# Two hybrid blocks of attention, gating and recurrence over 512 tokens

A Trainium2 kernel in Tile, and a series of changes to it. Each change is traced through the code, then its result is given.

Operands are split into a high and a low F32R part by `split`, and matmuls add three products (`PASSES`) in PSUM. A main generator runs the projections while side generators run attention, norms and the recurrence. `run` interleaves them by the keys that `post` sets and `when` waits for. `Plan` records the instructions that have outputs, each with its data edges (`preds`), its slot edges (`after_of`) and the first-access order of each tag (`begun`). `order()` then simulates the engines, and its lists become manual edges on every engine but the tensor engine, which keeps code order through `_queue`. Tile adds its own data, bank and slot edges, so the kernel can be built only if both sets of edges agree.

## The inputs

The reference program's inputs, by name, type and shape:

~~~text
x: float32 [1, 512, 2048]
meta_tokens: float32 [16, 2048]
pre_norm_g: float32 [1, 2048]
w_in: float32 [1, 2048, 6656]
q_norm_g: float32 [1, 128]
k_norm_g: float32 [1, 128]
lambda_q1: float32 [1, 64]
lambda_k1: float32 [1, 64]
lambda_q2: float32 [1, 64]
lambda_k2: float32 [1, 64]
subln_g: float32 [1, 128]
w_out: float32 [1, 2048, 2048]
post_norm_g: float32 [1, 2048]
norm_gain_2: float32 [1, 2048]
w_in_2: float32 [1, 2048, 6144]
q_norm_gain_2: float32 [1, 128]
k_norm_gain_2: float32 [1, 128]
conv_w_2: float32 [1, 4, 1024]
conv_b_2: float32 [1, 1024]
lru_w_a_2: float32 [1, 8, 128, 128]
lru_b_a_2: float32 [1, 1024]
lru_w_x_2: float32 [1, 8, 128, 128]
lru_b_x_2: float32 [1, 1024]
lru_lambda_2: float32 [1, 1024]
w_out_2: float32 [1, 2048, 2048]
~~~

## The kernel

This version passes the check below. Parts that the changes do not touch are left out, as marked.

~~~python
import math
from contextlib import ExitStack, contextmanager
import concourse.bass as bass
import concourse.tile as tile
from concourse import mybir
from concourse.masks import make_identity
from concourse._compat import with_exitstack
F32 = mybir.dt.float32
F32R = mybir.dt.float32r
I32 = mybir.dt.int32
AF = mybir.ActivationFunctionType
ALU = mybir.AluOpType
AX = mybir.AxisListType
P = 128
D = 2048
KT = D // P
NTOK = 512
NT = NTOK // P
NM = 16
L = NM + NTOK
HL = L // 2
EPS = 1e-6
LAMBDA_INIT = 0.8 - 0.6 * math.exp(-0.3 * 0)
PAR_COLS = {}
def _par_layout():
    off = 0
    for name, n in (("g1", KT), ("g2", KT), ("subg", 1), ("gq2", 1), ("gk2", 1), ("cw", 32), ("cb", 8),
                    ("ba", 8), ("bx", 8), ("lam", 8)):
        PAR_COLS[name] = (off, n)
        off += n
    return off
NPAR = _par_layout()
SEVEN_COLS = {}
KS = 6
NCL = KT - 2 * KS
# ... lines 36 to 64 left out
UNITS = _units()
UIDX = {k: i for i, k in enumerate(UNITS)}
QK_LAST = (0, 2, 3, 1)
def _pairs():
    pairs = [(("GA", i), ("GA", i + 1)) for i in range(0, 8, 2)] + [(("GB", i), ("GB", i + 1)) for i in range(0, 8, 2)]
    for h in range(0, 8, 2):
        pairs += [(("QB", h), ("KB", h)), (("VB", h), ("VB", h + 1)), (("QB", h + 1), ("KB", h + 1))]
    return pairs
PAIRS = _pairs()
def _sequence():
    seq = [("VA", 0)] + [("QA0", kg) for kg in range(4)] + [("QA1", kg) for kg in range(4)] + [("VA", 1)]
    seq += [("O1", n, kg) for n in range(2) for kg in range(3)] + [("O1", 1, 3), ("O1", 0, 3)]
    seq += [("O1", n, kg) for _ in range(2) for n in (2, 3) for kg in range(4)]
    seq += [("XL", b) for _ in range(2) for b in range(8)]
    seq += [("GL", b) for b in range(8)] + [("GS", b) for b in range(8)]
    for c in range(4):
        if c % 2 == 0:
            seq += [("v", c // 2, kg) for kg in range(4)]
        seq += [("qk", c, kg) for kg in (QK_LAST if c == 3 else range(4))]
    seq += [("O2", n, kg) for n in range(4) for kg in (0, 2, 3)] + [("O2", n, 1) for n in range(4)]
    return [(("KA", i), h) for h in range(2) for i in range(2)] + [(u, h) for u in seq for h in range(2)]
class Plan:
    HOP = 40.0
    LEAD, SETTLED = 8000.0, 60000.0
    TABLES = ({"Tanh", "Exp", "Square", "Identity", "Copy"}, {"Exp", "Ln", "Abs", "Square", "Identity", "Copy"},
              {"Sqrt", "Square", "Identity", "Copy"})
    def __init__(self):
        self.ins, self.engine, self.cost, self.busy, self.func, self.preds = [], [], [], [], [], []
        self.nbytes = []
        self.parts, self.users, self.after_of, self.history = {}, {}, {}, {}
        self.turn_of, self.opened, self.newest, self.begun = {}, {}, {}, []
        self.behind, self.names = None, {}
    def own(self, ap, tag, bufs, following=()):
        h = self.history.setdefault(tag, [])
        self.turn_of[ap.name] = tag
        h.append(ap.name)
        before = list(following)
        if len(h) > bufs:
            before.append(h[-1 - bufs])
        self.after_of[ap.name] = before
        self.users[ap.name] = []
        return ap
    def _span(self, ap):
        if str(ap.space) == bass.MemoryType.PSUM:
            return ((0, 1),)
        dims = list(ap.ap)
        lo = ap.offset
        if str(ap.space) != bass.MemoryType.DRAM:
            lo %= dims[0][0]
            dims = dims[1:]
        hi, outer = lo + 1, []
        for step, n in sorted(dims):
            if step < 0:
                lo += step * (n - 1)
            elif step <= hi - lo or n == 1:
                hi += step * (n - 1)
            else:
                outer.append((step, n))
        spans = [(lo, hi)]
        for step, n in outer:
            if n * len(spans) > 16:
                spans = [(spans[0][0], spans[-1][1] + step * (n - 1))]
            else:
                spans = [(a + step * k, b + step * k) for k in range(n) for a, b in spans]
        return tuple(spans)
    def _costs(self, ins, e, op, n, width):
        if e == "PE":
            t = max(107.0, 4.4 + 0.4464 * n) if "float32r" in width else max(28.0, 0.8 * n)
            return t + 60.0, t
        if e == "DVE":
            t = 150.0 + (2.08 if op == "TensorTensorScan" else 1.05) * n
            return t, t - 70.0
        if e == "Activation":
            t = 200.0 + 0.85 * n + (190.0 if len(ins.outs) > 1 else 0.0)
            return t, t - 80.0
        t = {"TensorTensor": 400.0 + 2.6 * n, "TensorScalarPtr": 200.0 + 3.0 * n}.get(op, 400.0)
        return t, t
    def __call__(self, ins):
        op, e = type(ins).__name__[4:], str(ins.engine).split(".")[-1]
        aps = [[o.bass_ap for o in group if hasattr(o, "bass_ap")] for group in (ins.outs, ins.ins)]
        if not type(ins).__name__.startswith("Inst") or (not aps[0] and op != "LoadActFuncSet"):
            return
        i = len(self.ins)
        preds, begun = set(), set()
        if self.behind is not None and str(self.behind.engine) == str(ins.engine):
            preds.add(self.behind.name)
        preds = {self.names[p] for p in preds} if preds else set()
        pe = e == "PE"
        for writes, group in ((False, aps[1]), (True, aps[0])):
            for ap in group:
                name = ap.name
                if name.startswith("in_") or name.startswith("out_"):
                    continue
                for t in self.after_of.pop(name, ()):
                    preds.update(self.users.get(t, ()))
                if name in self.turn_of:
                    tag = self.turn_of.pop(name)
                    if tag in self.newest:
                        begun.add(self.newest[tag])
                    self.newest[tag] = self.opened[name] = i
                elif name in self.opened:
                    begun.add(self.opened[name])
                if name in self.users:
                    self.users[name].append(i)
                span = self._span(ap)
                w = writes or str(ap.space) == bass.MemoryType.PSUM
                parts = self.parts.setdefault(name, {})
                lo, hi = span[0][0], span[-1][1]
                for key in [k for k in parts if k[0][0] < hi and lo < k[-1][1]]:
                    if not any(a < d and c < b for a, b in key for c, d in span):
                        continue
                    writer, readers = parts[key]
                    if writer is not None:
                        preds.add(writer)
                    if w:
                        preds.update(readers.values())
                        if key == span or (len(span) == 1 and lo <= key[0][0] and key[-1][1] <= hi):
                            del parts[key]
                if w:
                    parts[span] = [i, {}]
                else:
                    parts.setdefault(span, [None, {}])[1]["PE" if pe else i] = i
        preds.discard(i)
        if pe:
            preds = {j for j in preds if self.engine[j] != "PE"}
            begun = {j for j in begun if self.engine[j] != "PE"}
        self.begun.append(begun - preds - {i})
        n = max([ap.free_size() for g in aps for ap in g] or [1])
        self.nbytes.append(0)
        if op == "DMACopy":
            nb = 4
            for _, k in aps[0][0].ap:
                nb *= k
            self.nbytes[-1] = nb
            cost, busy = (1300.0 + nb / 260.0, 60.0) if e == "SP" else (3300.0 + nb / 220.0, 870.0)
        elif op == "LoadActFuncSet":
            cost = busy = 1283.0
        else:
            if op == "TensorScalarPtr" and getattr(ins, "is_tensor_tensor_scan", False):
                op = "TensorTensorScan"
            if pe:
                n = aps[0][0].free_size()
            cost, busy = self._costs(ins, e, op, n, str(aps[1][0].dtype) if aps[1] else "")
        self.ins.append(ins)
        self.names[ins.name] = i
        self.engine.append(e)
        self.cost.append(cost)
        self.busy.append(busy)
        self.func.append(str(getattr(ins, "func", "")).split(".")[-1] if op == "Activation" else op)
        self.preds.append(preds)
    def order(self):
        N = len(self.ins)
        succs = [[] for _ in range(N)]
        for i, p in enumerate(self.preds):
            for j in p:
                succs[j].append(i)
        heirs = [[] for _ in range(N)]
        for i, p in enumerate(self.begun):
            for j in p:
                heirs[j].append(i)
        t, due = 0.0, [math.inf] * N
        for i in range(N):
            if self.engine[i] == "PE":
                due[i] = t
                t += self.busy[i]
        for i in range(N - 1, -1, -1):
            if self.engine[i] != "PE":
                due[i] = min([due[j] for j in succs[i]] + [t]) - self.cost[i] - self.HOP
                due[i] = min([due[i]] + [due[j] for j in heirs[i]])
        left = [len(p) + len(b) for p, b in zip(self.preds, self.begun)]
        at = [0.0] * N
        clock = {e: 0.0 for e in self.engine}
        ready = {e: [] for e in clock}
        pe = [i for i in range(N) if self.engine[i] == "PE"]
        pe_next, table, pipe = 0, [1], 0.0
        done = {e: [] for e in clock}
        for i in range(N):
            if not left[i]:
                ready[self.engine[i]].append(i)
        count = 0
        self.start, self.fin, self.due = [0.0] * N, [0.0] * N, due
        def wanted(i):
            now = due[pe[min(pe_next, len(pe) - 1)]]
            return not self.nbytes[i] or now > self.SETTLED or due[i] - self.LEAD <= now
        eager = False
        while count < N:
            best = None
            for e, r in ready.items():
                if e == "PE":
                    if pe_next == len(pe) or left[pe[pe_next]]:
                        continue
                    i = pe[pe_next]
                    s = max(clock[e], at[i])
                else:
                    r = [i for i in r if eager or wanted(i)]
                    if not r:
                        continue
                    s = max(clock[e], min(at[i] for i in r))
                if best is None or s < best[0]:
                    best = (s, e)
            if best is None:
                eager = True
                continue
            s, e = best
            if e == "PE":
                i = pe[pe_next]
                pe_next += 1
            else:
                def rank(i):
                    other = e == "Activation" and self.ins[i] and self.switch(i, table[0])
                    return due[i] + (4000.0 if other else 0.0)
                i = min((i for i in ready[e] if at[i] <= s and (eager or wanted(i))), key=rank)
                eager = False
                ready[e].remove(i)
            if e == "Activation":
                if self.func[i] == "LoadActFuncSet":
                    table[0] = None
                elif self.switch(i, table[0]):
                    s += 1283.0 if table[0] is not None else 0.0
                    table[0] = next(k for k, fs in enumerate(self.TABLES) if self.func[i] in fs)
            self.start[i] = s
            clock[e] = s + self.busy[i]
            end = s + self.cost[i]
            if self.nbytes[i]:
                lat = 1300.0 if e == "SP" else 2400.0
                pipe = max(clock[e] + lat / 2, pipe) + self.nbytes[i] * (1.0 if e == "SP" else 1.2) / 260.0
                end = pipe + lat / 2
            self.fin[i] = end
            done[e].append(i)
            count += 1
            for j, when in [(j, end + self.HOP) for j in succs[i]] + [(j, s) for j in heirs[i]]:
                left[j] -= 1
                at[j] = max(at[j], when)
                if not left[j] and self.engine[j] != "PE":
                    ready[self.engine[j]].append(j)
        self.end = clock
        return done
    def switch(self, i, table):
        f = self.func[i]
        return f in ("Tanh", "Exp", "Square", "Identity", "Abs", "Ln", "Sqrt") and (
            table is None or f not in self.TABLES[table])
@with_exitstack
def hybrid_two_block_kernel(ctx: ExitStack, tc: tile.TileContext, wp, wq, wc, xT, xtok, par, lvec, cst, rg, pg, lruw, out):
# ... lines 308 to 313 left out
    def issue_after(ins):
        plan.behind = ins
        with tc.issue_after(ins):
            yield
        plan.behind = None
    sb = ctx.enter_context(tc.tile_pool(name="sb", bufs=1))
    psj = ctx.enter_context(tc.tile_pool(name="psj", bufs=4, space=bass.MemoryType.PSUM))
    ps1 = ctx.enter_context(tc.tile_pool(name="ps1", bufs=1, space=bass.MemoryType.PSUM))
    dram = ctx.enter_context(tc.tile_pool(name="dram", bufs=1, space=bass.MemoryType.DRAM))
    def T(shape, tag, dt=F32, bufs=1):
        return plan.own(sb.tile(shape, dt, tag=tag, name=tag, bufs=bufs), tag, bufs)
    def small(n):
        return T([P, 16], "sm", F32, 16)[:, :n]
    def pjt():
        return plan.own(psj.tile([P, 512], F32, tag="pj", name="pj"), "pj", 4)
    def evac2(dst, ps):
        for c in range(2):
            act.copy(dst[:, c * HL : (c + 1) * HL], ps[c][:, :HL])
    pss_stack = ExitStack()
    pss_pool = [pss_stack.enter_context(tc.tile_pool(name="pss", bufs=1, space=bass.MemoryType.PSUM))]
    def pst():
        return plan.own(pss_pool[0].tile([P, 2, 512], F32, tag="pss", name="pss"), "pss", 1)
    def pst_banks():
        t = pss_pool[0].tile([P, 512], F32, tag="bank", name="bank", bufs=2)
        return plan.own(t, "bank", 2, plan.history["pss"][-1:])
    def ptt():
        return plan.own(ps1.tile([P, 4, P], F32, tag="ptt", name="ptt"), "ptt", 1)
    def pmt():
        return plan.own(ps1.tile([P, 512], F32, tag="pmt", name="pmt"), "pmt", 1)
    def et(n=L):
        return T([P, L], "e", F32, 6)[:, :n]
    def f(ap):
        return ap.bitcast(F32)
    def flat(ap):
        return ap.rearrange("p a b -> p (a b)")
    def halves(ap):
        return ap.rearrange("p (a b) -> p a b", a=2)
    def blocks(ap, n=P):
        return ap.rearrange("p (a b) -> p a b", b=n)
    def split(hi, lo, src):
        act.copy(hi, src)
        dve.tensor_tensor(lo, src, f(hi), ALU.subtract)
    def rsqrt(ss, n, inv):
        v, y, t = small(n), small(n), small(n)
# ... lines 358 to 366 left out
    order_only = mybir.DependencyInfo(mybir.DependencyClass.NoSync, mybir.DependencyReason.DATA)
    state = {"clock": 0.0, "last": None}
    ready = {"pss": 0.0, "ptt": 0.0, "pmt": 0.0, "pt": 0.0, "calm": 0.0}
    room = {"e": 3}
    def _queue(ins, cost):
        if state["last"] is not None:
            tc.add_manual_dep(ins, state["last"], order_only, reason="order on the tensor engine")
        state["last"] = ins.name
        state["clock"] += cost
    def mm(out, lhsT, rhs, start, stop):
        n = out.free_size()
        cost = max(107.0, n / 2.4) if rhs.dtype == F32R else max(110.0, n * 1.68)
        _queue(nc.tensor.matmul(out, lhsT, rhs, start=start, stop=stop).ins, cost)
    def tr(out, in_, identity):
        _queue(nc.tensor.transpose(out, in_, identity).ins, 110.0)
    HOP = 300.0
    def post(key, ns=0.0):
        ready[key] = state["clock"] + (ns + HOP if ns else 0.0)
    def hold(key):
        ready[key] = math.inf
    def take_e(n):
        room["e"] -= n
    def give_e(n):
        room["e"] += n
    def there(key):
        return ready.get(key, math.inf) <= state["clock"]
    def when(*keys):
        return keys
    def run(main, sides):
        gens = [*sides, main]
        wait = [()] * len(gens)
        def due(i):
            t = 0.0
            for k in wait[i]:
                if isinstance(k, int):
                    t = max(t, 0.0 if room["e"] >= k else math.inf)
                else:
                    t = max(t, ready.get(k, math.inf))
            return t
        while gens:
            times = [due(i) for i in range(len(gens))]
            i = next((i for i, t in enumerate(times) if t <= state["clock"]), None)
            if i is None:
                assert min(times) < math.inf, ("no step can be taken", wait)
                state["clock"] = min(times)
                continue
            try:
                wait[i] = next(gens[i]) or ()
            except StopIteration:
                del gens[i], wait[i]
    big = T([P, 2, KT, L], "big", F32R)
    class Later:
        def __init__(self, make):
            self.make, self.tile = make, None
        def whole(self):
            if self.tile is None:
                self.tile = self.make()
            return self.tile
        def __getitem__(self, index):
            return self.whole()[index]
    turn, turn_names = [None], []
    def next_turn(shapes):
# ... lines 429 to 431 left out
        pool_ = turn[0].enter_context(tc.tile_pool(name="turn", bufs=1))
        before, made = list(turn_names), []
        turn_names.clear()
        for i, (name, sh, dt) in enumerate(shapes):
            t = plan.own(pool_.tile(sh, dt, tag=f"turn{i}", name=name), name, 1, before)
            turn_names.append(t.name)
            made.append(t)
        return made
    early = Later(lambda: next_turn([("early", [P, KT * NTOK], F32)])[0])
    XO = 2 * KS * L
# ... lines 442 to 455 left out
    h1d = dram.tile([NTOK, D], F32, tag="h1d", name="h1d")
    gated = dram.tile([KT, P, NTOK], F32, tag="gated", name="gated")
    yd = dram.tile([KT, P, NTOK], F32, tag="yd", name="yd")
    qd = dram.tile([NT, P, NTOK], F32, tag="qd", name="qd")
    def par_of(name):
        o, n = PAR_COLS[name]
        return prm[:, o : o + n]
    AHEAD = 2
# ... lines 464 to 490 left out
    WS = KS * P
# ... lines 492 to 502 left out
    def sum_up(p, r, q):
        pool.dma_start(pair_raw[(p, r)], wq[p, q], accum_op=ALU.add)
    def produce(p, i):
        if p >= len(PAIRS):
            return
        r = lambda k: pair_raw[(p, k)]
        if i == 1:
            pair_w[(p, "at")] = dict(zip("abcd", w_slots))
        at = pair_w[(p, "at")]
        src, place = {1: (0, "a"), 2: (0, "b"), 4: (1, "c"), 5: (3, "d"), 6: (4, "a"), 3: (0, "c"), 8: (5, "d"),
                      7: (2, "c"), 9: (0, "b")}[i]
        n = NCL * P if i in (6, 8) else WS
        slot = at[place]
        w = halves(wsp_all[:, 2 * WS * slot : 2 * WS * slot + 2 * n])
        pair_w[(p, i)] = w
        split(w[:, 0], w[:, 1], r(src))
        if i == 1:
            sum_up(p, 0, 1)
        elif i == 2:
            sum_up(p, 0, 2)
        elif i == 3:
            sum_up(p, 0, 3)
        elif i == 4:
            load_raw(p, 4, raw_slot[(p, 1)])
        elif i == 5:
            load_raw(p, 5, raw_slot[(p, 3)])
        elif i == 6:
            w_slots[:] = [at["a"], at["d"], at["c"], at["b"]]
            load_raw(p + 1, 0, raw_slot[(p, 4)])
        elif i == 8:
            load_raw(p + 1, 1, raw_slot[(p, 5)])
            if p + 1 < len(PAIRS):
                sum_up(p + 1, 1, 2)
        elif i == 7:
            load_raw(p + 1, 2, raw_slot[(p, 2)])
        elif i == 9:
            load_raw(p + 1, 3, raw_slot[(p, 0)])
    PASSES = ((0, 0), (0, 1), (1, 0))
# ... lines 541 to 566 left out
    def fm_all(unit, ps, after_kt=None):
        return fm(unit, [(ps[0][:, :HL], (0, HL)), (ps[1][:, :HL], (HL, L))], after_kt)
# ... lines 569 to 571 left out
        def product(i, bank, x, c, first, last, n=KS):
            w = pair_w[(p, i)]
            for j in range(n):
                for pi, (ws, xs) in enumerate(PASSES):
                    mm(r[bank][:, c], w[:, ws, j * P : (j + 1) * P], x(xs, j), first and j == 0 and pi == 0,
                       last and j == n - 1 and pi == 2)
                yield
# ... lines 579 to 619 left out
    def fm_real(unit, ps, x0):
        return fm(unit, [(ps, (x0, x0 + NTOK))])
    def tm(units, x0, evac, kgs=range(4), toks=range(NT), before_unit=None, after_unit=None, chore=None):
        accs = {t: pjt() for t in toks}
        for i, unit in enumerate(units):
            kg, last = kgs[i], i == len(units) - 1
            if last:
                hold("calm")
            if before_unit:
                yield from before_unit(kg)
            if last:
                ws_ = [take(unit, 0), take(unit, 1, AHEAD - 1)]
                order = [(t, h) for t in accs for h in range(2)]
            else:
                order = [(t, h) for h in range(2) for t in accs]
            w, wh = None, -1
            for n, (t, h) in enumerate(order):
                if chore and n % 2:
                    chore()
                if last:
                    w = ws_[h]
                elif h != wh:
                    w, wh = take(unit, h), h
                for k2 in range(2):
                    kt = 4 * kg + 2 * h + k2
                    for pi, (ws, xs) in enumerate(PASSES):
                        mm(accs[t], big[:, xs, kt, x0 + t * P : x0 + (t + 1) * P], w[:, ws, k2 * 512 : (k2 + 1) * 512],
                           i == 0 and h == 0 and k2 == 0 and pi == 0, last and h == 1 and k2 == 1 and pi == 2)
                        yield
                if last and n % 4 == 3:
                    yield from evac({k: accs[k] for k in (t - 1, t)})
            if after_unit:
                after_unit(kg)
        post("calm", 2500)
# ... lines 654 to 705 left out
    CB = 2560
# ... lines 707 to 715 left out
    def diag(r, n=P):
        dg = et(P)
        dve.tensor_scalar(dg[:n, :n], ident[:n, :n], r, None, op0=ALU.mult)
        return dg
    def silu2(g_ps, rb, dst):
        g, th = et(512), et(512)
        dve.tensor_tensor(g, g_ps, rb, ALU.mult)
        ins = act.activation(th, g, AF.Tanh, scale=0.5).ins
        dve.scalar_tensor_tensor(dst, th, 1.0, g, op0=ALU.add, op1=ALU.mult)
        return ins
    def gate_y(slot, hf, o):
        y = ybuf[:, slot, hf * 256 : (hf + 1) * 256]
        dve.scalar_tensor_tensor(y, o, 0.5, y, op0=ALU.mult, op1=ALU.mult)
    def split_y(s):
        split(big[:, 0, s, :NTOK], big[:, 1, s, :NTOK], ybuf[:, s, :])
    def fetch_y(s):
        y = et(NTOK)
        nc.sync.dma_start(y, yd[s])
        split(big[:, 0, s, :NTOK], big[:, 1, s, :NTOK], y)
# ... lines 735 to 738 left out
    GO = 4 * HL
# ... lines 740 to 743 left out
        def fetch(j):
            x = et(), et()
            for t, kt in zip(x, (j, KS + j)):
                nc.sync.dma_start(t, xT[kt])
            return x
# ... lines 749 to 775 left out
    def tile_cols(j):
        return slice(NM + j * P, NM + (j + 1) * P) if j < NT else slice(0, NM)
    def v_tiles(src, tail_i, r=None):
# ... lines 779 to 796 left out
        return vt, vs
    def pv_steps(h, tag, e, cols, vt, vs, use, extra=(), before=None):
        for hf in range(2):
            yield when("pt", "ptt", (tag, h, 2 * hf))
# ... lines 801 to 853 left out
        def table(t, src, n, gi, scale):
            g = ropeg[:, gi * P : (gi + 1) * P].unsqueeze(1).broadcast_to([P, n, P])
            dve.scalar_tensor_tensor(blocks(t), blocks(src), scale, g, op0=ALU.mult, op1=ALU.mult)
# ... lines 857 to 898 left out
    def side_va(g):
        yield when(("kv", 2 + g), "rnat", "pss")
        va[g] = v_tiles(kvraw[2 + g], g, rnat)
        post("pss", 3900)
        post(("va", g), 3500)
# ... lines 904 to 949 left out
    def a_sums(h, e):
# ... lines 951 to 953 left out
        def fetch(hf):
            i = gins[0]
            gins[0] = i + 1
            ys[hf] = gin[:, i % 3 * 256 : i % 3 * 256 + 256]
            nc.sync.dma_start(ys[hf], gated[h][:, hf * 256 : (hf + 1) * 256])
        def use(hf, o):
            y = ys[hf]
            dve.scalar_tensor_tensor(y, o, 0.5, y, op0=ALU.mult, op1=ALU.mult)
            nc.sync.dma_start(yd[h][:, hf * 256 : (hf + 1) * 256], y)
        yield from pv_steps(h, "ea", e, lambda j: slice(j * P, min(L, (j + 1) * P)), lambda: va[g][0], lambda: va[g][1],
                            use, (), fetch)
        post(("y", h), 4000)
# ... lines 966 to 968 left out
    def b_values(h, vt):
        yield when(("projv", h), "pss", *([("sumb", h - 2)] if h > 1 else [("suma",)]))
        vt[:] = v_tiles(vs_[h % 2], h % 2)
        post(("vused", h))
        post("pss", 3900)
        post(("vb", h), 3500)
    def b_scores(h, e):
# ... lines 976 to 979 left out
        q2t = T([P, 2, 512], "qq", F32R, 2)
        act.copy(q2t[0:64, 0], qs_[0:64])
        act.copy(q2t[64:128, 1], qs_[64:128])
        dve.tensor_tensor(q2t[64:128, 0], qs_[0:64], f(q2t[0:64, 0]), ALU.subtract)
        dve.tensor_tensor(q2t[0:64, 1], qs_[64:128], f(q2t[64:128, 1]), ALU.subtract)
# ... lines 985 to 988 left out
        kb = kb_[0]
        act.copy(kb[0:64, 0], ks_[0:64])
        act.copy(kb[64:128, 1], ks_[64:128])
        act.copy(kb[64:128, 0], ks_[0:64])
        act.copy(kb[0:64, 1], ks_[64:128])
        dve.tensor_tensor(kb[0:64, 2], ks_[0:64], f(kb[0:64, 0]), ALU.subtract)
        dve.tensor_tensor(kb[64:128, 3], ks_[64:128], f(kb[64:128, 1]), ALU.subtract)
        post(("qkused", h))
        post(("qkb", h), 6000)
        def scores(qt, m, l):
            qsl = slice(qt * P, (qt + 1) * P)
            s = pst()
            for c in range(2):
                mm(s[:, c, :HL], q2t[:, m, qsl], kb[:, m, c * HL : (c + 1) * HL], True, False)
            for c in range(2):
                mm(s[:, c, :HL], q2t[:, m, qsl], kb[:, 2 + m, c * HL : (c + 1) * HL], False, True)
            x = et()
            nm = small(1)
            b0 = 384 - qt * P
            dve.tensor_tensor_reduce(out=halves(x), in0=s[:, :, :HL], in1=halves(bias[:, b0 : b0 + L]),
                                     scale=1.0, scalar=3e38, op0=ALU.add, op1=ALU.min, accum_out=nm)
            post("pss", 2600.0)
            act.activation(x, x, AF.Exp, scale=-1.0, bias=nm, accum_out=l[:, m : m + 1])
            return x
        for qt in range(4):
            l = small(4)
            yield when(("qkb", h), "pss", 2)
            take_e(2)
            e0 = scores(qt, 0, l)
            yield when("pss")
            e1 = scores(qt, 1, l)
            dve.reciprocal(l[:, 2:4], l[:, 0:2])
# ... lines 1021 to 1027 left out
    def b_sums(h, e, vt):
        yield when(("vb", h))
        def use(hf, o):
            act.activation(osq[:, hf * 256 : (hf + 1) * 256], o, AF.Square)
            act.copy(osb[:, hf * 256 : (hf + 1) * 256], o)
        y = gin[:, :NTOK]
        def fetch(hf):
            if hf == 0:
                nc.sync.dma_start(y, gated[8 + h])
# ... lines 1037 to 1043 left out
        ssp = pmt()
        mm(ssp, ones_r, sh, True, False)
        mm(ssp, ones_r, sl, False, True)
        with issue_after(lnload[0]):
            act.activation(orr, ssp, AF.Ln, scale=1.0 / P, bias=eps_tile)
# ... lines 1049 to 1059 left out
    yt = Later(lambda: blocks(flat(ybuf.whole()), D))
    pgb = ar[:, 0:2048]
    def side_pair(p):
        yield when(("o1", p))
        toks = (2 * p, 2 * p + 1)
        xs = {}
# ... lines 1066 to 1105 left out
    def A(b):
        return ar[:, (b % 4) * 512 : (b % 4 + 1) * 512]
    def V(b):
        return ar[:, 2048 + (b % 4) * 512 : 2048 + (b % 4 + 1) * 512]
    def U(b):
        return ar[:, 4096 + (b % 4) * 512 : 4096 + (b % 4 + 1) * 512]
    sqrts = [None]
    def side_lru(b):
# ... lines 1114 to 1143 left out
        if b == 7:
            pss_stack.close()
            pss_pool[0] = ctx.enter_context(tc.tile_pool(name="psb", bufs=2, space=bass.MemoryType.PSUM))
# ... lines 1147 to 1210 left out
    def sb_sums(h, e, vt):
        for hf in range(2):
# ... lines 1213 to 1230 left out
            for j in range(nj):
                c = slice(P, 256) if j == nj - 1 else slice(0, 256)
                for pi, (a, b) in enumerate(PASSES):
                    mm(o[:, c], vt[0][:, a, j, :], pt[:, b, j, c], j == 0 and pi == 0, j == nj - 1 and pi == 2)
            post("pt")
            post("pmt", 2800)
# ... lines 1237 to 1239 left out
    def main_work():
# ... lines 1241 to 1252 left out
        def qa(c):
            def evac(accs):
                yield when("rbc", *([] if c else [("va", 0), ("kr", 0), ("kr", 1)]))
                for t in accs:
                    if c:
                        x = et(NTOK)
                        act.mul(x, accs[t], rnat[:, t : t + 1])
                        nc.sync.dma_start(qd[t], x)
                    else:
                        act.mul(qraw[:, t, :], accs[t], rnat[:, t : t + 1])
            yield from tm([(f"QA{c}", kg) for kg in range(4)], NM, evac)
            post(("qs", c) if c else ("qa", c), 1000)
        yield from qa(0)
        yield from qa(1)
        def last_x2k1(kt):
            if kt == KS - 1:
                post("x2k1")
            elif kt == 11:
                for r in range(4):
                    load_raw(0, r, r)
                sum_up(0, 1, 2)
                produce(0, 1)
                produce(0, 4)
        yield from value(1, last_x2k1)
        produce(0, 2)
        produce(0, 5)
        yield when("xs")
        banks = [pjt() for _ in range(4)]
        r0, r1, r2_, r3 = banks
        HR = HL - NM
        pair_no = {pair: i for i, pair in enumerate(PAIRS)}
        last_tanh = [None]
        def gates(name, i):
            slot = i + (8 if name == "GB" else 0)
            ga, gb = [None], [None]
            def silu(g, s):
                th = et(NTOK)
                last_tanh[0] = act.activation(th, g, AF.Tanh, scale=0.5).ins
                dve.scalar_tensor_tensor(g, th, 1.0, g, op0=ALU.add, op1=ALU.mult)
                nc.sync.dma_start(gated[s], g)
                post(("gate", s), 4500)
            def evac_a1():
                ga[0] = et(NTOK)
                dve.tensor_tensor(ga[0][:, :HR], r0[:, NM:HL], p1s[:, NM:], ALU.add)
                return ()
# ... lines 1298 to 1304 left out
            def evac_a2():
                g = ga[0]
                dve.tensor_tensor(g[:, HR:], r3[:, :HL], us[:], ALU.subtract)
                dve.tensor_tensor(g, g, rbq, ALU.mult)
                silu(g, slot)
                return ()
# ... lines 1311 to 1317 left out
        def split_ready(kt):
            if there(("y", kt)) and kt not in ysplit:
                ysplit.add(kt)
                fetch_y(kt)
        def qkb(h):
            def evac_a1():
                if h:
                    yield when(("qkused", h - 1))
                dve.tensor_tensor(qs_[:, :HR], r0[:, NM:HL], p1s[:, NM:], ALU.add)
            def evac_b():
                dve.tensor_tensor(ks_[:, :HL], r1[:, :HL], wv[:], ALU.add)
                dve.tensor_tensor(ks_[:, HL:], r2_[:, :HL], ts[:], ALU.add)
                dve.tensor_tensor(ks_, ks_, rbc, ALU.mult)
                return ()
            def evac_a2():
                dve.tensor_tensor(qs_[:, HR:], r3[:, :HL], us[:], ALU.subtract)
                dve.scalar_tensor_tensor(qs_, qs_, -0.125, rbq, op0=ALU.mult, op1=ALU.mult)
                return ()
            def after():
                barred[0] = len(seq)
                for _ in load_next():
                    pass
                for kt in range(KS):
                    split_ready(kt)
            yield from seven(pair_no[(("QB", h), ("KB", h))], banks, NM, 0, evac_a1, evac_b, evac_a2,
                             after if h == 7 else None)
            post(("projb", h), 1500)
        def vvb(h):
            va_, vb_ = vs_
            def evac_a1():
                yield when(("vused", h - 1) if h else ("suma",))
                dve.tensor_tensor(va_[:, :HL], r0[:, :HL], p1s[:], ALU.add)
            def evac_b():
                dve.tensor_tensor(vb_[:, :HL], r1[:, :HL], wv[:], ALU.add)
                dve.tensor_tensor(vb_[:, HL:], r2_[:, :HL], ts[:], ALU.add)
                dve.tensor_tensor(vb_, vb_, rbc, ALU.mult)
                return ()
            def evac_a2():
                dve.tensor_tensor(va_[:, HL:], r3[:, :HL], us[:], ALU.subtract)
                dve.tensor_tensor(va_, va_, rbc, ALU.mult)
                return ()
            yield from seven(pair_no[(("VB", h), ("VB", h + 1))], banks, 0, 0, evac_a1, evac_b, evac_a2)
            post(("projv", h), 3000)
            post(("projv", h + 1), 3000)
        for h in range(0, 8, 2):
            yield from qkb(h)
            yield from vvb(h)
            yield from qkb(h + 1)
        more = T([P, 2048], "x1s")
        part = [[ar[:, c : c + 512] for c in (2560, 4608, 5120, 5632)],
                [more[:, c : c + 512] for c in range(0, 2048, 512)]]
        def o1_evac(n, from_part=None):
            c = slice(n * 512, (n + 1) * 512)
            def evac(accs):
                yield when("pgb")
                for t in accs:
                    y = accs[t]
                    if from_part:
                        y = from_part[t]
                        dve.tensor_tensor(y, accs[t], y, ALU.add)
                    dve.tensor_tensor(yt[:, t, c], y, pgb[:, c], ALU.mult)
                    act.activation(et(512), y, AF.Square, accum_out=ssy[:, t, n : n + 1])
            return evac
        def to_part(n):
            def evac(accs):
                yield when(("vused", 7), ("qkused", 7))
                for t in accs:
                    act.copy(part[n][t], accs[t])
            return evac
        def o1(n, kgs, evac, toks=range(NT)):
            def slots(kg):
                for s in range(4 * kg, 4 * kg + 4):
                    yield when(("y", s))
                    split_ready(s)
                if kg == 3 and "pgb" not in ready:
                    nc.sync.dma_start(pgb, pg)
                    post("pgb")
            def next_slot():
                s = next((s for s in range(KT) if there(("y", s)) and s not in ysplit), None)
                if s is not None:
                    split_ready(s)
            yield from tm([("O1", n, kg) for kg in kgs], 0, evac, kgs, toks, slots, None, next_slot)
        yield from o1(0, (0, 1, 2), to_part(0))
        yield from o1(1, (0, 1, 2), to_part(1))
        yield from o1(1, (3,), o1_evac(1, part[1]))
        yield from o1(0, (3,), o1_evac(0, part[0]))
        for p in range(2):
            for n in (2, 3):
                yield from o1(n, range(4), o1_evac(n), (2 * p, 2 * p + 1))
            post(("o1", p), 1000)
        for hf in range(2):
            yield when(("x2", hf))
            hc = slice(hf * 256, (hf + 1) * 256)
            for b4 in range(2):
                ps = [pjt(), pjt()]
                aps = []
                for i in range(4):
                    ap = ps[i // 2][:, (i % 2) * 256 : (i % 2) * 256 + 256]
                    yield from fm(("XL", 4 * b4 + i), [(ap, (hf * 256, (hf + 1) * 256))])
                    aps.append(ap)
                yield when(("r2", hf))
                for i in range(4):
                    b = 4 * b4 + i
                    dve.tensor_tensor(ybuf[:, b, hc], aps[i], rb2[:, hc], ALU.mult)
                    if hf:
                        post(("xl", b))
# ... lines 1424 to 1435 left out
        def sb_v(c):
            def evac(accs):
                if c:
                    yield when(("vused", 0, 2))
                for t in accs:
                    act.mul(raws[2][:, t, :], accs[t], r2[:, t : t + 1])
                yield
            yield from tm([("v", c, kg) for kg in range(4)], 0, evac)
            post(("v", c))
        def sb_qk(c):
# ... lines 1446 to 1449 left out
            def free_slots(kg):
                free.extend(range(4 * kg, 4 * kg + 4))
            def next_slot():
                if free:
                    split_y(free.pop(0))
            def evac(accs):
                if c > 1:
                    yield when(("qkused", c - 2, 2))
                for t in accs:
                    last[0] = act.mul(raw[:, t, :], accs[t], r2[:, t : t + 1]).ins
                yield
            kgs = QK_LAST if c == 3 else range(4)
# ... lines 1462 to 1477 left out
        def res(n, t):
            if n < 3:
                return ybuf[:, (8, 9, 10, 11, 12, 13, 14, 15, 0, 1, 2, 3)[n * 4 + t], :]
            return ar[:, t * 512 : (t + 1) * 512]
        late = list(range(4, 8))
        def late_slot():
            if late and there(("ys", late[0])):
                split_y(late.pop(0))
        for n in range(4):
            if n == 3:
                yield when(("ys", 7))
            for t in range(NT):
                nc.sync.dma_start(res(n, t), h1d[t * P : (t + 1) * P, n * 512 : (n + 1) * 512])
            def add(accs):
                for t in accs:
                    dve.tensor_tensor(res(n, t), accs[t], res(n, t), ALU.add)
                yield
# ... lines 1495 to 1498 left out
        for n in range(4):
            def add_out(accs):
                for t in accs:
                    dve.tensor_tensor(res(n, t), accs[t], res(n, t), ALU.add)
                    nc.sync.dma_start(out[t * P : (t + 1) * P, n * 512 : (n + 1) * 512], res(n, t))
                yield
            yield from tm([("O2", n, 1)], 0, add_out, (1,))
    def side_qa1():
        yield when(("qaused", 0), ("qs", 1))
        for t in range(NT):
            nc.sync.dma_start(qraw[:, t, :], qd[t])
        post(("qa", 1), 3500)
# ... lines 1511 to 1523 left out
    for e, nodes in plan.order().items():
        if e != "PE":
            for a, b in zip(nodes, nodes[1:]):
                tc.add_manual_dep(plan.ins[b], plan.ins[a].name, order_only, reason="order planned")
# ... lines 1528 to 1570 left out
def _constants():
# ... lines 1572 to 1574 left out
    col = np.concatenate([np.zeros(NM), np.tile(np.arange(64), 8)]).astype(np.float32)
# ... lines 1576 to 1586 left out
_ORDER = ("wp", "wq", "wc", "xT", "xtok", "par", "lvec", "cst", "rg", "pg", "lruw")
def kernel(**inputs):
# ... lines 1589 to 1596 left out
    for name in _ORDER:
        a = packed[name]
        arrays[f"in_{name}"] = a
        args.append(nc.dram_tensor(f"in_{name}", a.shape, _mybir.dt.from_np(a.dtype), kind="ExternalInput").ap())
    args.append(nc.dram_tensor("out_0", (NTOK, D), F32, kind="ExternalOutput").ap())
# ... lines 1602 to 1606 left out
~~~

## The check

Each version is built for the chip and then run in the instruction-level simulator with its race detector on. The run must end, and the outputs must be finite and agree with the reference within bounds. A version can fail by a data race (a PSUM bank conflict among them), a semaphore race, a deadlock, NaN or inf, wrong values, a read of memory that it has not written, or a refusal by the build. The simulator fills memory that was never written with NaN and refuses most reads of bytes that still belong to an earlier tile. Tile gives a tile its slot at its first write; tiles of one tag take their slots in the order in which the code first writes them, while other ready work may be reordered; a deadlock over slots is found when the kernel is built.

## Change 1, to the kernel above

~~~diff
--- before.py
+++ after.py
@@ -85,7 +85,6 @@
     return [(("KA", i), h) for h in range(2) for i in range(2)] + [(u, h) for u in seq for h in range(2)]
 class Plan:
     HOP = 40.0
-    LEAD, SETTLED = 8000.0, 60000.0
     TABLES = ({"Tanh", "Exp", "Square", "Identity", "Copy"}, {"Exp", "Ln", "Abs", "Square", "Identity", "Copy"},
               {"Sqrt", "Square", "Identity", "Copy"})
     def __init__(self):
@@ -106,27 +105,19 @@
         return ap
     def _span(self, ap):
         if str(ap.space) == bass.MemoryType.PSUM:
-            return ((0, 1),)
+            return 0, 1
         dims = list(ap.ap)
         lo = ap.offset
         if str(ap.space) != bass.MemoryType.DRAM:
             lo %= dims[0][0]
             dims = dims[1:]
-        hi, outer = lo + 1, []
-        for step, n in sorted(dims):
+        hi = lo + 1
+        for step, n in dims:
             if step < 0:
                 lo += step * (n - 1)
-            elif step <= hi - lo or n == 1:
+            else:
                 hi += step * (n - 1)
-            else:
-                outer.append((step, n))
-        spans = [(lo, hi)]
-        for step, n in outer:
-            if n * len(spans) > 16:
-                spans = [(spans[0][0], spans[-1][1] + step * (n - 1))]
-            else:
-                spans = [(a + step * k, b + step * k) for k in range(n) for a, b in spans]
-        return tuple(spans)
+        return lo, hi
     def _costs(self, ins, e, op, n, width):
         if e == "PE":
             t = max(107.0, 4.4 + 0.4464 * n) if "float32r" in width else max(28.0, 0.8 * n)
@@ -150,7 +141,7 @@
             preds.add(self.behind.name)
         preds = {self.names[p] for p in preds} if preds else set()
         pe = e == "PE"
-        for writes, group in ((False, aps[1]), (True, aps[0])):
+        for w, group in ((False, aps[1]), (True, aps[0])):
             for ap in group:
                 name = ap.name
                 if name.startswith("in_") or name.startswith("out_"):
@@ -166,24 +157,20 @@
                     begun.add(self.opened[name])
                 if name in self.users:
                     self.users[name].append(i)
-                span = self._span(ap)
-                w = writes or str(ap.space) == bass.MemoryType.PSUM
+                lo, hi = self._span(ap)
                 parts = self.parts.setdefault(name, {})
-                lo, hi = span[0][0], span[-1][1]
-                for key in [k for k in parts if k[0][0] < hi and lo < k[-1][1]]:
-                    if not any(a < d and c < b for a, b in key for c, d in span):
-                        continue
+                for key in [k for k in parts if k[0] < hi and lo < k[1]]:
                     writer, readers = parts[key]
                     if writer is not None:
                         preds.add(writer)
                     if w:
                         preds.update(readers.values())
-                        if key == span or (len(span) == 1 and lo <= key[0][0] and key[-1][1] <= hi):
+                        if lo <= key[0] and key[1] <= hi:
                             del parts[key]
                 if w:
-                    parts[span] = [i, {}]
+                    parts[(lo, hi)] = [i, {}]
                 else:
-                    parts.setdefault(span, [None, {}])[1]["PE" if pe else i] = i
+                    parts.setdefault((lo, hi), [None, {}])[1]["PE" if pe else i] = i
         preds.discard(i)
         if pe:
             preds = {j for j in preds if self.engine[j] != "PE"}
@@ -242,11 +229,7 @@
             if not left[i]:
                 ready[self.engine[i]].append(i)
         count = 0
-        self.start, self.fin, self.due = [0.0] * N, [0.0] * N, due
-        def wanted(i):
-            now = due[pe[min(pe_next, len(pe) - 1)]]
-            return not self.nbytes[i] or now > self.SETTLED or due[i] - self.LEAD <= now
-        eager = False
+        self.start = [0.0] * N
         while count < N:
             best = None
             for e, r in ready.items():
@@ -256,15 +239,11 @@
                     i = pe[pe_next]
                     s = max(clock[e], at[i])
                 else:
-                    r = [i for i in r if eager or wanted(i)]
                     if not r:
                         continue
                     s = max(clock[e], min(at[i] for i in r))
                 if best is None or s < best[0]:
                     best = (s, e)
-            if best is None:
-                eager = True
-                continue
             s, e = best
             if e == "PE":
                 i = pe[pe_next]
@@ -273,8 +252,7 @@
                 def rank(i):
                     other = e == "Activation" and self.ins[i] and self.switch(i, table[0])
                     return due[i] + (4000.0 if other else 0.0)
-                i = min((i for i in ready[e] if at[i] <= s and (eager or wanted(i))), key=rank)
-                eager = False
+                i = min((i for i in ready[e] if at[i] <= s), key=rank)
                 ready[e].remove(i)
             if e == "Activation":
                 if self.func[i] == "LoadActFuncSet":
@@ -289,7 +267,6 @@
                 lat = 1300.0 if e == "SP" else 2400.0
                 pipe = max(clock[e] + lat / 2, pipe) + self.nbytes[i] * (1.0 if e == "SP" else 1.2) / 260.0
                 end = pipe + lat / 2
-            self.fin[i] = end
             done[e].append(i)
             count += 1
             for j, when in [(j, end + self.HOP) for j in succs[i]] + [(j, s) for j in heirs[i]]:
@@ -380,8 +357,9 @@
     def tr(out, in_, identity):
         _queue(nc.tensor.transpose(out, in_, identity).ins, 110.0)
     HOP = 300.0
+    pace = [1.0]
     def post(key, ns=0.0):
-        ready[key] = state["clock"] + (ns + HOP if ns else 0.0)
+        ready[key] = state["clock"] + (ns * pace[0] + HOP if ns else 0.0)
     def hold(key):
         ready[key] = math.inf
     def take_e(n):
@@ -1007,7 +985,7 @@
             b0 = 384 - qt * P
             dve.tensor_tensor_reduce(out=halves(x), in0=s[:, :, :HL], in1=halves(bias[:, b0 : b0 + L]),
                                      scale=1.0, scalar=3e38, op0=ALU.add, op1=ALU.min, accum_out=nm)
-            post("pss", 2600.0)
+            post("pss", 3800)
             act.activation(x, x, AF.Exp, scale=-1.0, bias=nm, accum_out=l[:, m : m + 1])
             return x
         for qt in range(4):
@@ -1278,6 +1256,7 @@
         produce(0, 5)
         yield when("xs")
         banks = [pjt() for _ in range(4)]
+        pace[0] = 1.35
         r0, r1, r2_, r3 = banks
         HR = HL - NM
         pair_no = {pair: i for i, pair in enumerate(PAIRS)}
@@ -1363,6 +1342,7 @@
             yield from qkb(h)
             yield from vvb(h)
             yield from qkb(h + 1)
+        pace[0] = 1.0
         more = T([P, 2048], "x1s")
         part = [[ar[:, c : c + 512] for c in (2560, 4608, 5120, 5632)],
                 [more[:, c : c + 512] for c in range(0, 2048, 512)]]
~~~

The change gives `_span` one enclosing interval, counts a PSUM access as a write only for outputs, drops the `wanted` gate from `order()`, and rescales `post` delays. Two things are to be checked: whether the order planned for readers of one PSUM bank on different engines agrees with the order Tile enforces there, and whether `del parts[key]` under the enclosing interval loses no dependency.

A PSUM tile has the single key `(0, 1)`, and `w` is now true only for `aps[0]`, so two reads of it give each other no edge. For `n` 2 and 3 `o1_evac` reads `accs[t]` twice: `dve.tensor_tensor(yt[:, t, c], y, pgb[:, c], ALU.mult)`, then `act.activation(et(512), y, AF.Square, ...)`. Tile serialises any two engines' accesses to one bank of a tile in code order, reads included, since two engines on a bank collide (the Trainium skill, "PSUM — Partial Sum Buffer"). The plan lacks that edge and lists the square by readiness and `due`.

A `split` can close the circle. Say Activation lists the square, then `act.copy(hi, src)`; DVE lists the subtract that reads `hi`, then the product. The square waits for the product (bank), the product for the subtract (list), the subtract for the copy (data), the copy for the square (list).

At `del parts[key]` the new writer has taken the key's writer and readers into `preds`, and any later access inside the key overlaps `(lo, hi)`, so nothing is lost. The planned lists contradict Tile's bank order, and scheduling at the close of `TileContext` stops.

Verdict: it deadlocks.

Result: the version deadlocked.

~~~text
DeadlockException: Deadlock detected!
  line 1582, in kernel: with _tile.TileContext(nc) as tc:
~~~

## Change 2, to the kernel above

~~~diff
--- before.py
+++ after.py
@@ -1363,27 +1363,24 @@
             yield from qkb(h)
             yield from vvb(h)
             yield from qkb(h + 1)
-        more = T([P, 2048], "x1s")
-        part = [[ar[:, c : c + 512] for c in (2560, 4608, 5120, 5632)],
-                [more[:, c : c + 512] for c in range(0, 2048, 512)]]
-        def o1_evac(n, from_part=None):
+        barred[0] = len(seq)
+        part = [ar[:, c : c + 512] for c in (2560, 4608, 5120, 5632)]
+        def o1_evac(n, from_part=False):
             c = slice(n * 512, (n + 1) * 512)
             def evac(accs):
                 yield when("pgb")
                 for t in accs:
                     y = accs[t]
                     if from_part:
-                        y = from_part[t]
+                        y = part[t]
                         dve.tensor_tensor(y, accs[t], y, ALU.add)
                     dve.tensor_tensor(yt[:, t, c], y, pgb[:, c], ALU.mult)
                     act.activation(et(512), y, AF.Square, accum_out=ssy[:, t, n : n + 1])
             return evac
-        def to_part(n):
-            def evac(accs):
-                yield when(("vused", 7), ("qkused", 7))
-                for t in accs:
-                    act.copy(part[n][t], accs[t])
-            return evac
+        def to_part(accs):
+            yield when(("vused", 7), ("qkused", 7))
+            for t in accs:
+                act.copy(part[t], accs[t])
         def o1(n, kgs, evac, toks=range(NT)):
             def slots(kg):
                 for s in range(4 * kg, 4 * kg + 4):
@@ -1397,10 +1394,9 @@
                 if s is not None:
                     split_ready(s)
             yield from tm([("O1", n, kg) for kg in kgs], 0, evac, kgs, toks, slots, None, next_slot)
-        yield from o1(0, (0, 1, 2), to_part(0))
-        yield from o1(1, (0, 1, 2), to_part(1))
-        yield from o1(1, (3,), o1_evac(1, part[1]))
-        yield from o1(0, (3,), o1_evac(0, part[0]))
+        yield from o1(0, (0, 1, 2), to_part)
+        yield from o1(1, range(4), o1_evac(1))
+        yield from o1(0, (3,), o1_evac(0, True))
         for p in range(2):
             for n in (2, 3):
                 yield from o1(n, range(4), o1_evac(n), (2 * p, 2 * p + 1))
~~~

The change drops `more`, keeps partial sums only for column block 0 of `O1`, accumulates block 1 over all four groups in one `tm` call, and sets `barred[0]` beforehand. Two things are to be checked: whether the `O1` units are still taken in the order of `_sequence()`, and whether block 1 can hold its four `pj` banks while `slots(3)` waits for `("y", 12)` to `("y", 15)`.

`_sequence()` lists `("O1", n, kg)` for `n` 0 and 1 with `kg` 0 to 2, then `("O1", 1, 3)` and `("O1", 0, 3)`. The new calls take (0,0), (0,1), (0,2), then (1,0) to (1,3), then (0,3), each with half 0 before half 1. That is the listed order. `barred[0] = len(seq)` is the value that `after` of `qkb(7)` also assigns.

Block 1 fills its four `pj` banks in groups 0 to 2 and keeps them while `slots(3)` waits for `("y", 12)` to `("y", 15)`. The printed steps of heads 4 to 7 write `pst()` in `scores` and `pmt()` in `b_sums`, neither of which is a `pj` tile, and their `projb` and `projv` keys were posted before `O1`. So no printed step needs a freed `pj` slot for the wait to end, and in the kernel above block 0 already holds its four banks across `slots(1)` and `slots(2)` in the same way.

The start flag is set once per bank, at `i == 0 and h == 0 and k2 == 0 and pi == 0`. A start elsewhere clears only its own 2 KiB bank (the Trainium skill, "PSUM — Partial Sum Buffer"), so the open sums survive. `part` keeps four slices of `ar`, all outside `pgb`'s columns 0 to 2047.

Verdict: it passes the check.

Result: the version passed the check.

## Change 3, to the kernel above

~~~diff
--- before.py
+++ after.py
@@ -85,7 +85,6 @@
     return [(("KA", i), h) for h in range(2) for i in range(2)] + [(u, h) for u in seq for h in range(2)]
 class Plan:
     HOP = 40.0
-    LEAD, SETTLED = 8000.0, 60000.0
     TABLES = ({"Tanh", "Exp", "Square", "Identity", "Copy"}, {"Exp", "Ln", "Abs", "Square", "Identity", "Copy"},
               {"Sqrt", "Square", "Identity", "Copy"})
     def __init__(self):
@@ -96,7 +95,7 @@
         self.behind, self.names = None, {}
     def own(self, ap, tag, bufs, following=()):
         h = self.history.setdefault(tag, [])
-        self.turn_of[ap.name] = tag
+        self.turn_of[ap.name] = h[-1] if h else None
         h.append(ap.name)
         before = list(following)
         if len(h) > bufs:
@@ -106,27 +105,19 @@
         return ap
     def _span(self, ap):
         if str(ap.space) == bass.MemoryType.PSUM:
-            return ((0, 1),)
+            return 0, 1
         dims = list(ap.ap)
         lo = ap.offset
         if str(ap.space) != bass.MemoryType.DRAM:
             lo %= dims[0][0]
             dims = dims[1:]
-        hi, outer = lo + 1, []
-        for step, n in sorted(dims):
+        hi = lo + 1
+        for step, n in dims:
             if step < 0:
                 lo += step * (n - 1)
-            elif step <= hi - lo or n == 1:
+            else:
                 hi += step * (n - 1)
-            else:
-                outer.append((step, n))
-        spans = [(lo, hi)]
-        for step, n in outer:
-            if n * len(spans) > 16:
-                spans = [(spans[0][0], spans[-1][1] + step * (n - 1))]
-            else:
-                spans = [(a + step * k, b + step * k) for k in range(n) for a, b in spans]
-        return tuple(spans)
+        return lo, hi
     def _costs(self, ins, e, op, n, width):
         if e == "PE":
             t = max(107.0, 4.4 + 0.4464 * n) if "float32r" in width else max(28.0, 0.8 * n)
@@ -166,24 +157,21 @@
                     begun.add(self.opened[name])
                 if name in self.users:
                     self.users[name].append(i)
-                span = self._span(ap)
+                lo, hi = self._span(ap)
                 w = writes or str(ap.space) == bass.MemoryType.PSUM
                 parts = self.parts.setdefault(name, {})
-                lo, hi = span[0][0], span[-1][1]
-                for key in [k for k in parts if k[0][0] < hi and lo < k[-1][1]]:
-                    if not any(a < d and c < b for a, b in key for c, d in span):
-                        continue
+                for key in [k for k in parts if k[0] < hi and lo < k[1]]:
                     writer, readers = parts[key]
                     if writer is not None:
                         preds.add(writer)
                     if w:
                         preds.update(readers.values())
-                        if key == span or (len(span) == 1 and lo <= key[0][0] and key[-1][1] <= hi):
+                        if lo <= key[0] and key[1] <= hi:
                             del parts[key]
                 if w:
-                    parts[span] = [i, {}]
+                    parts[(lo, hi)] = [i, {}]
                 else:
-                    parts.setdefault(span, [None, {}])[1]["PE" if pe else i] = i
+                    parts.setdefault((lo, hi), [None, {}])[1]["PE" if pe else i] = i
         preds.discard(i)
         if pe:
             preds = {j for j in preds if self.engine[j] != "PE"}
@@ -242,11 +230,7 @@
             if not left[i]:
                 ready[self.engine[i]].append(i)
         count = 0
-        self.start, self.fin, self.due = [0.0] * N, [0.0] * N, due
-        def wanted(i):
-            now = due[pe[min(pe_next, len(pe) - 1)]]
-            return not self.nbytes[i] or now > self.SETTLED or due[i] - self.LEAD <= now
-        eager = False
+        self.start = [0.0] * N
         while count < N:
             best = None
             for e, r in ready.items():
@@ -256,15 +240,11 @@
                     i = pe[pe_next]
                     s = max(clock[e], at[i])
                 else:
-                    r = [i for i in r if eager or wanted(i)]
                     if not r:
                         continue
                     s = max(clock[e], min(at[i] for i in r))
                 if best is None or s < best[0]:
                     best = (s, e)
-            if best is None:
-                eager = True
-                continue
             s, e = best
             if e == "PE":
                 i = pe[pe_next]
@@ -273,8 +253,7 @@
                 def rank(i):
                     other = e == "Activation" and self.ins[i] and self.switch(i, table[0])
                     return due[i] + (4000.0 if other else 0.0)
-                i = min((i for i in ready[e] if at[i] <= s and (eager or wanted(i))), key=rank)
-                eager = False
+                i = min((i for i in ready[e] if at[i] <= s), key=rank)
                 ready[e].remove(i)
             if e == "Activation":
                 if self.func[i] == "LoadActFuncSet":
@@ -289,7 +268,6 @@
                 lat = 1300.0 if e == "SP" else 2400.0
                 pipe = max(clock[e] + lat / 2, pipe) + self.nbytes[i] * (1.0 if e == "SP" else 1.2) / 260.0
                 end = pipe + lat / 2
-            self.fin[i] = end
             done[e].append(i)
             count += 1
             for j, when in [(j, end + self.HOP) for j in succs[i]] + [(j, s) for j in heirs[i]]:
@@ -380,8 +358,9 @@
     def tr(out, in_, identity):
         _queue(nc.tensor.transpose(out, in_, identity).ins, 110.0)
     HOP = 300.0
+    pace = [1.0]
     def post(key, ns=0.0):
-        ready[key] = state["clock"] + (ns + HOP if ns else 0.0)
+        ready[key] = state["clock"] + (ns * pace[0] + HOP if ns else 0.0)
     def hold(key):
         ready[key] = math.inf
     def take_e(n):
@@ -1007,7 +986,7 @@
             b0 = 384 - qt * P
             dve.tensor_tensor_reduce(out=halves(x), in0=s[:, :, :HL], in1=halves(bias[:, b0 : b0 + L]),
                                      scale=1.0, scalar=3e38, op0=ALU.add, op1=ALU.min, accum_out=nm)
-            post("pss", 2600.0)
+            post("pss", 3800)
             act.activation(x, x, AF.Exp, scale=-1.0, bias=nm, accum_out=l[:, m : m + 1])
             return x
         for qt in range(4):
@@ -1278,6 +1257,7 @@
         produce(0, 5)
         yield when("xs")
         banks = [pjt() for _ in range(4)]
+        pace[0] = 1.35
         r0, r1, r2_, r3 = banks
         HR = HL - NM
         pair_no = {pair: i for i, pair in enumerate(PAIRS)}
@@ -1363,6 +1343,7 @@
             yield from qkb(h)
             yield from vvb(h)
             yield from qkb(h + 1)
+        pace[0] = 1.0
         more = T([P, 2048], "x1s")
         part = [[ar[:, c : c + 512] for c in (2560, 4608, 5120, 5632)],
                 [more[:, c : c + 512] for c in range(0, 2048, 512)]]
~~~

The change stores the previous tile's name in `turn_of`, gives `_span` one enclosing interval, removes the `wanted` gate, and rescales `post` delays. Two things are to be checked: whether `_span`'s interval covers every byte an access touches, and whether the lookup in `newest` still places each tile's first write behind that of the preceding tile of its tag.

`_span` moves `lo` down for a negative step and `hi` up for every other one, so the interval encloses each element that the pattern names. Gaps only add edges from earlier to later code, and a deleted key lies inside the new one. This place holds.

`own` stores `h[-1]`, the preceding tile's name, but the lookup still runs `if tag in self.newest` and files its entry as `self.newest[tag]`. Only one tile has a given predecessor, so that tile alone reads and writes the key and never finds it. The sole shared key is `None`, the first tile of each tag. Of the tag's own order only `after_of` remains: tile k waits for the users of tile k−6 under "e", or k−16 under "sm".

Up to six neighbouring "e" tiles thus have no tag order in the plan. Take two such tiles, both opened on DVE. When the later tile's first write is ready first, DVE lists it first, and the manual edge holds the earlier tile's first write behind it. Tile opens the earlier tile first and holds the later tile's first write behind the earlier tile's. Each waits for the other, and the schedule made at the close of `TileContext` cannot advance.

Verdict: it deadlocks.

Result: the version deadlocked.

~~~text
DeadlockException: Deadlock detected!
  line 1583, in kernel: with _tile.TileContext(nc) as tc:
~~~
